# A change to a kernel

A Trainium2 kernel in raw Bass. Each change is traced through the code before it is run; then its result is given, and at the end why.

## The inputs

From the reference program:

~~~python
D_MODEL = 2048
BATCH = 1
SEQ = 256
DEPTH = 1
ATTN_HEAD_DIM = 128
ATTN_HEADS = D_MODEL // ATTN_HEAD_DIM
ATTN_WIDTH = ATTN_HEADS * ATTN_HEAD_DIM
MOBA_BLOCK = 256
MOBA_TOPK = 3
QUERY_CHUNK = 32
SSM_EXPAND = 2
SSM_INNER = SSM_EXPAND * D_MODEL
SSM_HEAD_DIM = 64
SSM_HEADS = SSM_INNER // SSM_HEAD_DIM
SSM_GROUPS = 8
SSM_STATE = 128
SSM_CONV = 4
SSM_CHUNK = 128
SSM_CONV_DIM = SSM_INNER + 2 * SSM_GROUPS * SSM_STATE
N_BRANCHES = 2
D_FF = 4 * D_MODEL
IN_SPLITS = (ATTN_WIDTH, ATTN_WIDTH, ATTN_WIDTH, SSM_INNER, SSM_CONV_DIM, SSM_HEADS, N_BRANCHES * D_MODEL)
IN_COLS = 3 * ATTN_WIDTH + SSM_INNER + SSM_CONV_DIM + SSM_HEADS + N_BRANCHES * D_MODEL
EPS = 1e-6
NEG_INF = -1e30
kernel_name = "hybrid_moba_ssd_gated_block"
_drawn_inputs = setup_inputs
def setup_inputs(seed: int = 0) -> dict:
    key = jax.random.key(seed)
    ks = jax.random.split(key, 18)
    f32 = jnp.float32
    def normal(k, shape, scale):
        return jax.random.normal(k, shape, f32) * scale
    x = normal(ks[0], (BATCH, SEQ, D_MODEL), 1.0)
    mix_norm_w = 1.0 + normal(ks[1], (DEPTH, D_MODEL), 0.02)
    w_in = normal(ks[2], (DEPTH, D_MODEL, IN_COLS), D_MODEL ** -0.5)
    q_norm_w = 1.0 + normal(ks[3], (DEPTH, ATTN_HEAD_DIM), 0.02)
    k_norm_w = 1.0 + normal(ks[4], (DEPTH, ATTN_HEAD_DIM), 0.02)
    conv_w = normal(ks[5], (DEPTH, SSM_CONV, SSM_CONV_DIM), SSM_CONV ** -0.5)
    conv_b = normal(ks[6], (DEPTH, SSM_CONV_DIM), 0.01)
    dt0 = jnp.exp(jax.random.uniform(ks[7], (DEPTH, SSM_HEADS), f32, math.log(1e-3), math.log(1e-1)))
    dt_bias = dt0 + jnp.log(-jnp.expm1(-dt0))
    a_log = jnp.log(jax.random.uniform(ks[8], (DEPTH, SSM_HEADS), f32, 1.0, 16.0))
    d_skip = 1.0 + normal(ks[9], (DEPTH, SSM_HEADS), 0.02)
    ssm_norm_w = 1.0 + normal(ks[10], (DEPTH, SSM_INNER), 0.02)
    w_attn_out = normal(ks[11], (DEPTH, ATTN_WIDTH, D_MODEL), ATTN_WIDTH ** -0.5)
    w_ssm_out = normal(ks[12], (DEPTH, SSM_INNER, D_MODEL), SSM_INNER ** -0.5)
    w_out = normal(ks[13], (DEPTH, D_MODEL, D_MODEL), D_MODEL ** -0.5)
    mlp_norm_w = 1.0 + normal(ks[14], (DEPTH, D_MODEL), 0.02)
    w_up = normal(ks[15], (DEPTH, D_MODEL, D_FF), D_MODEL ** -0.5)
    w_down = normal(ks[16], (DEPTH, D_FF, D_MODEL), D_FF ** -0.5)
    return {"x": x, "mix_norm_w": mix_norm_w, "w_in": w_in, "q_norm_w": q_norm_w, "k_norm_w": k_norm_w,
            "conv_w": conv_w, "conv_b": conv_b, "dt_bias": dt_bias, "a_log": a_log, "d_skip": d_skip,
            "ssm_norm_w": ssm_norm_w, "w_attn_out": w_attn_out, "w_ssm_out": w_ssm_out, "w_out": w_out,
            "mlp_norm_w": mlp_norm_w, "w_up": w_up, "w_down": w_down}
def setup_inputs(seed=0):
    import zlib
    import numpy as np
    out = dict(_drawn_inputs(seed))
    spreads = {}
    factors = {'mix_norm_w': 3.267,
     'q_norm_w': 8.0,
     'k_norm_w': 8.0,
     'conv_b': 7.886,
     'd_skip': 200.0,
     'ssm_norm_w': 16.128,
     'mlp_norm_w': 10.126}
    for name, (base, spread) in spreads.items():
        noise = np.random.default_rng([zlib.crc32(name.encode()), seed]).standard_normal(out[name].shape)
        drawn = base * np.exp(spread * noise) if base else spread * noise
        out[name] = __import__('jax').numpy.asarray(drawn.astype(out[name].dtype))
    for name, factor in factors.items():
        out[name] = (out[name] * factor).astype(out[name].dtype)
    return out
~~~

## The kernel

This version passes the check below. Parts that the changes do not touch are left out, as marked.

~~~python
import concourse.bass as bass
from concourse import mybir
from contextlib import ExitStack
D = 2048
T = 256
P = 128
NTOK = T // P
HD = 128
NH = D // HD
INNER = 2 * D
SHD = 64
SNH = INNER // SHD
# ... lines 13 to 22 left out
COLS = 512
KT = D // P
UK = 2
US = KT // UK
# ... lines 27 to 32 stand in the diff
B_GATE = 40
B_SSM = 44
B_OUT = 52
B_MLP = 56
def build(nc, x, mix_norm_w, w_in, q_norm_w, k_norm_w, conv_w, conv_b, dt_bias, a_log, d_skip, ssm_norm_w,
# ... lines 38 to 48 left out
    with ctx:
        BASE = 16512
        KB = 1024
# ... lines 52 to 55 left out
        raw = [sb(f"raw{s}", "RAW", 4096 * s, [P, UK, COLS]) for s in range(SLOTS)]
        whi = [sb(f"whi{s}", "HI", 4096 * s, [P, UK, COLS], f32r) for s in range(SLOTS)]
        wlo = [sb(f"wlo{s}", "LO", 4096 * s, [P, UK, COLS], f32r) for s in range(SLOTS)]
        xT_hi = sb("xT_hi", "A", 0, [P, KT, T], f32r)
        xT_lo = sb("xT_lo", "A", 16 * KB, [P, KT, T], f32r)
# ... lines 61 to 93 left out
        x_in = sb("x_in", "E", 0, [P, NTOK, D])
# ... lines 95 to 106 left out
        M = sb("M", "W", 0, [P, HG, P])
# ... lines 108 to 170 left out
        rstd2 = small("rstd2", [P, 2])
        assert BASE + at["W"] + woff[0] <= 229344, (woff[0], 229344 - BASE - at["W"])
        dts = [sb(f"dts{i}", "C", 12 * KB + 512 * i, [P, NTOK, SNH]) for i in range(8)]
# ... lines 174 to 180 stand in the diff
            return ctx.enter_context(nc.semaphore(name))
        raw_in = [sem(f"raw_in{s}") for s in range(SLOTS)]
        half_in = sem("half_in")
        half_hi = sem("half_hi")
        half_lo = sem("half_lo")
        hi_ready = sem("hi_ready")
# ... lines 187 to 193 stand in the diff
        blank_ready = sem("blank_ready")
        const_step = sem("const_step")
        const_ready = sem("const_ready")
        mix_loaded = sem("mix_loaded")
        mix_T = sem("mix_T")
        mix_ready = sem("mix_ready")
# ... lines 200 to 206 stand in the diff
        xsq_done = sem("xsq_done")
        xms_done = sem("xms_done")
        rstd1_ready = sem("rstd1_ready")
# ... lines 210 to 330 left out
        def _(sp):
# ... lines 332 to 375 left out
            def x_turn(m, a):
                sp.wait_ge(x_halved, m - 3)
                if m > 4:
                    sp.wait_ge(c_out, m - 4)
                src = x_half_last if m == 11 else x_half
                sp.dma_start_transpose(x_tiles[:, a, :, :], src[:, a, :, :].rearrange("p c t -> p (c t)")) \
                    .then_inc(x_turned, 16)
            def conv_turns(j, s):
                if s in (0, 1) and 2 <= j <= 12:
                    c_turn(j - 2, s)
                if s in (4, 5) and 7 <= j <= 12:
                    x_turn(j - 3, s - 4)
                if s in (2, 3) and j == 13:
                    c_turn(11, s - 2)
                if s in (6, 7) and j == 13:
                    x_turn(10, s - 6)
                if s in (3, 4) and j == 15:
                    x_turn(11, s - 3)
# ... lines 394 to 406 left out
            def load_block(b, w, row0, col0, gate=None, turn=None, conv=None, q=None, k=None, probs=None, m=None, h=None):
                for s in range(SLOTS if isinstance(b, int) and b == 0 else 0, US):
                    sp.wait_ge(lo_ready, US * b + s - SLOTS + 1)
                    src = w[bass.ds(row0 + s * UK * P, UK * P), bass.ds(col0, COLS)]
                    sp.dma_start(raw[s % SLOTS][:, :, :], src.rearrange("(k p) n -> p k n", p=P)) \
                        .then_inc(raw_in[s % SLOTS], 16)
                    if turn is not None and s >= US - 2:
                        r_turn(turn, s - US + 2)
# ... lines 415 to 418 left out
                    if q is not None and s >= US - 2:
                        q_turn(q, s - US + 2)
# ... lines 421 to 429 left out
            for kk in range(UK):
                sp.dma_start(raw[0][:, kk, :], w_in[kk * P:(kk + 1) * P, Q0:Q0 + COLS]) \
                    .then_inc((half_in, raw_in[0])[kk], 16)
            for s in range(1, SLOTS):
                sp.dma_start(raw[s][:, :, :],
                             w_in[s * UK * P:(s + 1) * UK * P, Q0:Q0 + COLS].rearrange("(k p) n -> p k n", p=P)) \
# ... lines 436 to 442 stand in the diff
            sp.wait_ge(dec_exp, 1)
            for c in range(NTOK):
                sp.dma_start(arows[c, :, :, :].rearrange("g h l -> (g h) l"), acumT[0:SNH, c * P:(c + 1) * P]) \
                    .then_inc(arows_stored, 16)
            for g in range(1, 4):
                load_block(B_QKV + 3 * g, w_in, 0, Q0 + g * COLS, k=g - 1, probs={1: 4 * g - 5} if g > 1 else None)
                load_block(B_QKV + 3 * g + 1, w_in, 0, K0 + g * COLS, probs={2: 4 * g - 4, 7: 4 * g - 3})
                load_block(B_QKV + 3 * g + 2, w_in, 0, V0 + g * COLS, q=g, probs={4: 4 * g - 2})
# ... lines 451 to 497 left out
        @block.tensor
        def _(pe):
# ... lines 500 to 531 stand in the diff
                if later(uses):
                    pe.wait_ge(set_free[k], uses)
                for s in range(from_unit, US):
                    if ready:
                        ready(s)
                    pe.wait_ge(hi_ready, US * b + s + 1)
                    pe.wait_ge(lo_ready, US * b + s + 1)
                    sl = s % SLOTS
                    for t in range(NTOK):
                        for kk in range(UK):
                            kt = kt0 + s * UK + kk
                            dst = SETS[k][t][:, :]
                            xh = hi[:, kt, t * P:(t + 1) * P]
                            xl = lo[:, kt, t * P:(t + 1) * P]
                            mm(dst, xh, whi[sl][:, kk, :], start=(s == 0 and kk == 0), stop=False)
                            mm(dst, xh, wlo[sl][:, kk, :], start=False, stop=False)
                            last = mm(dst, xl, whi[sl][:, kk, :], start=False, stop=(s == US - 1 and kk == UK - 1))
                        if first and t == 0 and s == US - 1:
                            last.then_inc(first, 1)
                    last.then_inc(unit_used, 1)
                    for f in (after or {}).get(s, ()):
                        f()
            def keep_clock(n):
                for _ in range(n):
                    mm(ps[1][:, 0:P], blank[:, :], blank[:, :], start=True, stop=True)
            pe.wait_ge(blank_ready, 1)
            keep_clock(4)
# ... lines 559 to 584 stand in the diff
                    if hh == 0:
                        pe.wait_ge(set_free[2], g + 1)
                    if later(n):
                        pe.wait_ge(aT_lo_done, n)
                    mm(ps[7][:, 0:T], v_st[:, 0, hh * HD:(hh + 1) * HD], probT[:, 0:T], start=True, stop=False)
                    mm(ps[7][:, P:T], v_st[:, 1, hh * HD:(hh + 1) * HD], probT[:, T:T + P], start=False,
# ... lines 591 to 603 left out
            def at_scores(n, hh):
                def f():
                    if later(n):
                        pe.wait_ge(biased, n)
                    mm(ps[6][:, 0:T], qT[:, hh, P:T], kT[:, hh, :], start=True, stop=True)
                    mm(ps[6][:, T:T + P], qT[:, hh, 0:P], kT[:, hh, 0:P], start=True, stop=True).then_inc(scores, 1)
                return f
            def par_transposes():
                pe.wait_ge(par_loaded, 16 * 7)
                pe.wait_ge(xT_lo_done, 6)
                nc.tensor.transpose(ps[4][:, 0:CW_C - MLP_C], prow[0:CW_C - MLP_C, 0, :],
                                    ident[0:CW_C - MLP_C, 0:CW_C - MLP_C])
                for i in range(2):
                    last = nc.tensor.transpose(ps[4][:, 128 * (i + 1):128 * (i + 1) + 96], prow[0:96, 1 + i, :],
                                               ident[0:96, 0:96])
                last.then_inc(par_T, 1)
            def dt_matmuls():
                pe.wait_ge(dtw_hi_done, 1)
                pe.wait_ge(dtw_lo_done, 1)
                mm(ps[6][:, 0:T], dtw_hl[:, 0, :], xT_hi[:, 0, :], start=True, stop=False)
                for kt in range(KT):
                    mm(ps[6][0:SNH, 0:T], dtw_hl[:, kt, 0:SNH], xT_lo[:, kt, :], start=False, stop=False)
                for kt in range(1, KT):
                    last = mm(ps[6][:, 0:T], dtw_hl[:, kt, :], xT_hi[:, kt, :], start=False, stop=(kt == KT - 1))
                last.then_inc(dt_mm, 1)
            def dt_transposes():
                pe.wait_ge(dtT_ready, 1)
                for t in range(NTOK):
                    last = transpose(ps[7][:, t * P:(t + 1) * P], dtT[:, t * P:(t + 1) * P])
                last.then_inc(dt_back, 1)
            def decay_matmuls():
                pe.wait_ge(dt_ready, 1)
                pe.wait_ge(mid_ready, 1)
                mm(ps[6][:, 0:SNH], strict[:, :], la[:, 0, :], start=True, stop=True)
                mm(ps[6][:, SNH:2 * SNH], tri[:, :], la[:, 1, :], start=True, stop=True)
                for c in range(NTOK):
                    mm(ps[6][:, (c + 2) * SNH:(c + 3) * SNH], tri_mid[:, :], la[:, c, :], start=True, stop=True)
                for c in range(NTOK):
                    last = mm(ps[6][0:SNH, T + c * P:T + (c + 1) * P], la[:, c, :], tri_mid[:, :], start=True,
# ... lines 643 to 655 stand in the diff
            pe.wait_ge(dec_exp, 1)
            def qkv_group(g):
                a = attention(g - 1)
                stream(B_QKV + 3 * g, 0, g, xT_hi, xT_lo, after=a[0])
                stream(B_QKV + 3 * g + 1, 1, g, xT_hi, xT_lo, after=a[1])
                stream(B_QKV + 3 * g + 2, 2, g, xT_hi, xT_lo, after=a[2])
# ... lines 662 to 665 left out
            stream(B_CONV, 0, 4, xT_hi, xT_lo, after=a[0])
            stream(B_CONV + 1, 1, 4, xT_hi, xT_lo, after=a[1])
            stream(B_CONV + 2, 0, 5, xT_hi, xT_lo, after=a[2])
            stream(B_CONV + 3, 1, 5, xT_hi, xT_lo)
            with pe.Fori(0, 4) as i:
                stream(B_CONV + 4 + 2 * i, 0, 6 + i, xT_hi, xT_lo)
                stream(B_CONV + 5 + 2 * i, 1, 6 + i, xT_hi, xT_lo)
            def ssd_off(n, g):
                def f():
# ... lines 675 to 678 left out
                    mm(ps[7][:, :], cb01[:, :], xd[:, :, :].rearrange("p h d -> p (h d)"), start=True,
                       stop=True).then_inc(off_mm, 1)
                return f
            def ssd_y(n, c, g):
                def f():
# ... lines 684 to 687 left out
                    for hh in range(HG):
                        last = mm(ps[6][:, hh * SHD:(hh + 1) * SHD], M[:, hh, :], xf[:, hh, :], start=True,
                                  stop=True)
                    last.then_inc(y_mm, 1)
                return f
            def ssd_after(n, c, g):
                def seg():
# ... lines 695 to 697 left out
                    mm(ps[6][:, 0:T - c * P], BTg[:, c * P:(c + 1) * P], CTg[:, c * P:T], start=True,
# ... lines 699 to 704 left out
            def ssd_blocks(j):
                b = B_SSD + 4 * j
                stream(b, 0, 10 + 2 * j, xT_hi, xT_lo, after=ssd_after(4 * j, 0, 2 * j))
                stream(b + 1, 1, 10 + 2 * j, xT_hi, xT_lo, after=ssd_after(4 * j + 1, 1, 2 * j))
                stream(b + 2, 0, 11 + 2 * j, xT_hi, xT_lo, after=ssd_after(4 * j + 2, 0, 2 * j + 1))
                stream(b + 3, 1, 11 + 2 * j, aT_hi, aT_lo, after=ssd_after(4 * j + 3, 1, 2 * j + 1))
# ... lines 711 to 713 left out
            with pe.Fori(0, 2) as i:
                for k in range(2):
                    stream(B_GATE + 2 * i + k, k, 18 + i, xT_hi, xT_lo)
            def m_transposes():
                pe.wait_ge(m_ready, 4)
                for c in range(4):
                    for t in range(NTOK):
                        o = (c % 2) * T + t * P
                        last = transpose(ps[4 + c // 2][:, o:o + P], m_st[:, t, c * P:(c + 1) * P])
                last.then_inc(m_T, 1)
            stream(B_SSM, 0, 20, sT_hi, sT_lo, ready=lambda s: pe.wait_ge(sT_lo_done, 2 * s + 2))
            stream(B_SSM + 1, 1, 20, sT_hi, sT_lo, kt0=KT, ready=lambda s: pe.wait_ge(sT_lo_done, KT + 2 * s + 2))
            def ssm_out(j):
                stream(B_SSM + 2 * j, 0, 20 + j, sT_hi, sT_lo)
                stream(B_SSM + 2 * j + 1, 1, 20 + j, sT_hi, sT_lo, kt0=KT)
# ... lines 729 to 731 left out
            def h_transposes(j):
                def f():
# ... lines 734 to 737 left out
                    for c in range(4):
                        for t in range(NTOK):
                            o = (c % 2) * T + t * P
                            last = transpose(ps[ba + c // 2][:, o:o + P],
                                             h[:, t, j * COLS + c * P:j * COLS + (c + 1) * P])
                    last.then_inc(h_T, 1)
# ... lines 744 to 749 left out
            stream(B_OUT, 0, 24, gT_hi, gT_lo, ready=merged_ready, after={2: [m_transposes]})
            for j in range(1, 4):
                stream(B_OUT + j, j % 2, 24 + j // 2, gT_hi, gT_lo, after={2: [h_transposes(2)]} if j == 3 else None)
# ... lines 753 to 757 left out
            def mlp(q):
                b = B_MLP + 8 * q
                for u in range(4):
                    if later(q) or u:
                        stream(b + u, u % 2, 26 + 4 * q + u // 2, hT_hi, hT_lo)
                    else:
                        stream(b, 0, 26, hT_hi, hT_lo, ready=h_ready, after={1: [h_transposes(3)]})
# ... lines 765 to 769 left out
                stream(b + 4, 0, 28 + 4 * q, fT_hi, fT_lo, ready=ff_ready)
                for d in range(1, 4):
                    stream(b + 4 + d, d % 2, 28 + 4 * q + d // 2, fT_hi, fT_lo, first=t0_used if d == 3 else None)
# ... lines 773 to 775 left out
        def _(act):
            A = nc.scalar.activation
            def split(b, s):
                if s >= US:
                    b, s = b + 1, s - US
                act.wait_ge(raw_in[s % SLOTS], 16 * ((US // SLOTS) * b + s // SLOTS + 1))
                if not (isinstance(b, int) and b == 0 and s < SLOTS):
                    act.wait_ge(unit_used, US * b + s - SLOTS + 1)
                A(whi[s % SLOTS][:, :, :], raw[s % SLOTS][:, :, :], ACT.Copy).then_inc(hi_ready, 1)
            def steps(b, work=None, last=False, early=None):
                for s in range(US):
                    for f in (early or {}).get(s, ()):
                        f()
                    if not (last and s + LEAD >= US):
                        split(b, s + LEAD)
                    for f in (work or {}).get(s, ()):
# ... lines 792 to 800 stand in the diff
            act.wait_ge(mix_T, 1)
# ... lines 802 to 826 stand in the diff
            def dtw_round():
                act.wait_ge(dtw_loaded, 16)
                A(dtw_hl[:, :, 0:SNH], dtw[:, :, :], ACT.Copy).then_inc(dtw_hi_done, 1)
# ... lines 830 to 834 left out
            def evac_qk(g, i, st):
                def f():
                    block_done(B_QKV + 3 * g + i)
# ... lines 838 to 841 left out
                    A(st[:, 0, :], SETS[i][0][:, :], ACT.Copy, scale=rstd1[:, 0:1])
                    A(st[:, 1, :], SETS[i][1][:, :], ACT.Copy, scale=rstd1[:, 1:2]).then_inc(set_free[i], 1)
                return f
            def evac_v(g):
                def f():
                    block_done(B_QKV + 3 * g + 2)
                    if later(g):
                        act.wait_ge(pv, 4 * g)
                    A(v_st[:, 0, :], SETS[2][0][:, :], ACT.Copy, scale=rstd1[:, 0:1])
                    A(v_st[:, 1, :], SETS[2][1][:, :], ACT.Copy, scale=rstd1[:, 1:2]).then_inc(set_free[2], 1)
                return f
            def q_halve(g):
                def f():
                    act.wait_ge(qk_normed, 2 * g + 1)
                    if later(g):
                        act.wait_ge(k_turned, 32 * g)
                    A(qk_half[:, :, :, :].rearrange("p a t n -> p a (t n)"),
                      halves(q_st[:, :, :].rearrange("p t n -> p (t n)")), ACT.Copy).then_inc(q_halved, 1)
                return f
            def copy_qT(g):
                def f():
                    act.wait_ge(q_joined, g + 1)
                    act.wait_ge(const_ready, 2)
                    if later(g):
                        act.wait_ge(scores, 4 * g)
                    A(qT[:, :, :], qk_both[:, :, :], ACT.Copy, scale=par[:, QN_C:QN_C + 1]).then_inc(qT_ready, 1)
                return f
            def k_halve(g):
                def f():
                    act.wait_ge(qk_normed, 2 * g + 2)
                    act.wait_ge(q_turned, 32 * g + 32)
                    A(qk_half[:, :, :, :].rearrange("p a t n -> p a (t n)"),
                      halves(k_st[:, :, :].rearrange("p t n -> p (t n)")), ACT.Copy).then_inc(k_halved, 1)
                return f
            def copy_kT(g):
                def f():
                    act.wait_ge(k_joined, g + 1)
                    if later(g):
                        act.wait_ge(scores, 4 * g)
                    A(kT[:, :, :], qk_both[:, :, :], ACT.Copy, scale=par[:, KN_C:KN_C + 1]).then_inc(kT_ready, 1)
# ... lines 882 to 892 left out
                def f():
                    act.wait_ge(normed, 2 * n + 2)
                    if later(n):
                        act.wait_ge(p_turned, 16 * n)
                    A(p_half[:, :, :], halves(prob[:, :]), ACT.Copy).then_inc(p_halved, 1)
                return f
            def at_hi(n):
                def f():
                    act.wait_ge(pv, n + 1)
                    A(aT_hi[:, bass.ds(n, 1), :].rearrange("p a t -> p (a t)"), ps[7][:, 0:T], ACT.Copy) \
                        .then_inc(aT_hi_done, 1)
# ... lines 904 to 935 left out
                A(eac[:, :], ps[6][:, SNH:2 * SNH], ACT.Exp).then_inc(dec_exp, 1)
            def add(d, step, f):
# ... lines 938 to 944 stand in the diff
                a = attention(4 * g - 4)
                add(a[0], 0, copy_kT(g - 1))
                steps(B_QKV + 3 * g, add(a[0], 7, evac_qk(g, 0, q_st)))
                add(a[1], 5, q_halve(g))
                steps(B_QKV + 3 * g + 1, add(a[1], 7, evac_qk(g, 1, k_st)))
                add(a[2], 4, k_halve(g))
                add(a[2], 5, copy_qT(g))
                steps(B_QKV + 3 * g + 2, add(a[2], 7, evac_v(g)))
# ... lines 953 to 955 left out
            def conv_evac(m, k):
                def f():
                    block_done(B_CONV + m)
                    if later(m):
                        act.wait_ge(c_halved, m)
                    A(c_st[:, 0, :], SETS[k][0][:, :], ACT.Copy, scale=rstd1[:, 0:1])
                    A(c_st[:, 1, :], SETS[k][1][:, :], ACT.Copy, scale=rstd1[:, 1:2]).then_inc(set_free[k], 1)
                return f
            def c_halve(m, k, staged):
                def f():
                    act.wait_ge(set_free[k], staged)
                    if later(m):
                        act.wait_ge(c_turned, 32 * m)
                    A(c_half[:, :, :, :].rearrange("p a t n -> p a (t n)"),
                      halves(c_st[:, :, :].rearrange("p t n -> p (t n)")), ACT.Copy).then_inc(c_halved, 1)
# ... lines 971 to 985 left out
                def f():
                    act.wait_ge(c_tap, 12 * m + 12)
                    A(dst, cacc[:, :, :], ACT.Silu).then_inc(c_silu, 1)
# ... lines 989 to 1022 left out
                def f():
                    act.wait_ge(seg_done, n + 1)
                    A(M[:, :, :], M[:, :, :], ACT.Exp).then_inc(dec_done, 1)
                return f
            def z_sigmoid(b, g):
                def f():
# ... lines 1029 to 1032 left out
                    for t in range(NTOK):
                        A(zs[:, t, :], SETS[0][t][:, :], ACT.Sigmoid, scale=rstd1[:, t:t + 1]).then_inc(z_sig, 1)
                return f
            def agate(b, j):
                def f():
                    block_done(b)
                    for t in range(NTOK):
                        i = A(merged[:, t, bass.ds(j * COLS, COLS)], SETS[1][t][:, :], ACT.Sigmoid,
                              scale=rstd1[:, t:t + 1])
                    i.then_inc(set_free[1], 1)
# ... lines 1043 to 1069 left out
            def sgate_evac(b, k, j):
                def f():
                    block_done(b)
                    for t in range(NTOK):
                        i = A(sgate[:, t, bass.ds(j * COLS, COLS)], SETS[k][t][:, :], ACT.Sigmoid,
                              scale=rstd1[:, t:t + 1])
                    i.then_inc(set_free[k], 1)
# ... lines 1077 to 1088 left out
            def s_hi(G):
                def f():
                    act.wait_ge(y_joined, G + 1)
                    for c in range(4):
                        kt = 4 * G + c
                        A(sT_hi[:, kt, :], yT[:, c, :], ACT.Copy,
                          scale=par[:, SSM_C + kt:SSM_C + kt + 1]).then_inc(sT_hi_done, 1)
# ... lines 1096 to 1100 left out
            def half_evac(j):
                def f():
# ... lines 1103 to 1108 left out
                    for t in range(NTOK):
                        i = A(s_half[:, t, :], SETS[0][t][:, :], ACT.Copy)
# ... lines 1111 to 1113 left out
                def f():
                    act.wait_ge(m_ready, j + 1)
                    if later(j):
                        act.wait_ge(m_turned, 32 * j)
                    A(m_half[:, :, :, :].rearrange("p a t n -> p a (t n)"),
                      halves(m_st[:, :, :].rearrange("p t n -> p (t n)")), ACT.Copy).then_inc(m_halved, 1)
                return f
            def g_hi(j):
                def f():
                    act.wait_ge(m_joined, j + 1)
                    A(gT_hi[:, bass.ds(4 * j, 4), :], mT[:, :, :], ACT.Copy).then_inc(gT_hi_done, 1)
# ... lines 1125 to 1138 left out
                def f():
                    act.wait_ge(set_free[j % 2], 25 + j // 2)
                    act.wait_ge(h_sq, 2 * j)
                    for t in range(NTOK):
                        A(zs[:, t, :], h[:, t, j * COLS:(j + 1) * COLS], ACT.Square,
                          accum_out=hss[:, t, j:j + 1]).then_inc(h_sq, 1)
# ... lines 1145 to 1156 left out
            def h_hi_joined(j):
                def f():
                    act.wait_ge(h_joined, j + 1)
                    for c in range(4):
                        kt = 4 * j + c
                        A(hT_hi[:, kt, :], mT[:, c, :], ACT.Copy,
                          scale=par[:, MLP_C + kt:MLP_C + kt + 1]).then_inc(hT_hi_done, 1)
                return f
            def h_hi(j):
                def f():
                    act.wait_ge(h_T, j - 1)
                    ba = 6 if j % 2 == 0 else 4
                    for c in range(4):
                        kt = 4 * j + c
                        A(hT_hi[:, kt, :], ps[ba + c // 2][:, (c % 2) * T:(c % 2 + 1) * T], ACT.Copy,
                          scale=par[:, MLP_C + kt:MLP_C + kt + 1]).then_inc(hT_hi_done, 1)
# ... lines 1173 to 1177 left out
            def relu(b, k, n):
                def f():
# ... lines 1180 to 1184 left out
                    for t in range(NTOK):
                        i = A(r_st[:, t, :], SETS[k][t][:, :], ACT.Relu, scale=rstd2[:, t:t + 1])
# ... lines 1187 to 1189 left out
                def f():
                    act.wait_ge(r_ready, n + 1)
                    if later(n):
                        act.wait_ge(r_turned, 32 * n)
                    A(r_half[:, :, :, :].rearrange("p a t n -> p a (t n)"),
                      halves(r_st[:, :, :].rearrange("p t n -> p (t n)")), ACT.Copy).then_inc(r_halved, 1)
                return f
            def f_hi(n, u):
                def f():
                    act.wait_ge(f_joined, n + 1)
                    A(fT_hi[:, 4 * u:4 * u + 4, :], f_st[:, :, :], ACT.Copy).then_inc(fT_hi_done, 1)
                return f
            def mlp(q, end=False):
# ... lines 1203 to 1212 left out
                for d in range(1, 4):
                    steps(b + 4 + d, last=end and d == 3)
# ... lines 1215 to 1219 left out
        def _(dve):
            V = nc.vector
            def split(b, s):
                if s >= US:
                    b, s = b + 1, s - US
                dve.wait_ge(hi_ready, US * b + s + 1)
                V.tensor_tensor(wlo[s % SLOTS][:, :, :], raw[s % SLOTS][:, :, :], fp(whi[s % SLOTS][:, :, :]),
                                ALU.subtract).then_inc(lo_ready, 1)
            def steps(b, work=None, last=False, early=None):
                for s in range(US):
                    for f in (early or {}).get(s, ()):
                        f()
                    if not (last and s + LEAD >= US):
                        split(b, s + LEAD)
                    for f in (work or {}).get(s, ()):
                        f()
            def block_done(b):
                dve.wait_ge(unit_used, US * b + US)
# ... lines 1238 to 1260 stand in the diff
                    .then_inc(dtw_lo_done, 1)
            def x_mean():
                dve.wait_ge(xsq_done, 2)
# ... lines 1264 to 1315 left out
                def f():
                    n = 2 * g + i
                    dve.wait_ge(qk_rstd, n + 1)
                    v = st[:, :, :].rearrange("p t (h d) -> p (t h) d", d=HD)
                    V.tensor_tensor(v, v, over(rqk[:, :], 2, HD), ALU.mult).then_inc(qk_normed, 1)
# ... lines 1321 to 1377 left out
                def f():
                    dve.wait_ge(aT_hi_done, n + 1)
                    V.tensor_tensor(aT_lo[:, bass.ds(n, 1), :].rearrange("p a t -> p (a t)"), ps[7][:, 0:T],
                                    fp(aT_hi[:, bass.ds(n, 1), :].rearrange("p a t -> p (a t)")),
                                    ALU.subtract).then_inc(aT_lo_done, 1)
# ... lines 1383 to 1392 left out
                    put(5 * hh + 2, at_norm(n0 + hh))
                    put(5 * hh + 8, at_lo(n0 + hh))
                return a
# ... lines 1396 to 1402 stand in the diff
                a = attention(4 * g - 4, g - 1)
                add(a[1], 1, qk_sums(g, 0))
# ... lines 1405 to 1409 left out
                for i in range(3):
                    steps(B_QKV + 3 * g + i, a[i])
# ... lines 1412 to 1483 left out
                def f():
                    dve.wait_ge(cbm_done, n + 1)
                    dve.wait_ge(dec_done, n + 1)
                    V.tensor_tensor(M[:, :, :], M[:, :, :], over(cbm[:, :], 1, HG), ALU.mult) \
                        .then_inc(M_ready, 1)
# ... lines 1489 to 1503 left out
            def z_gate(g):
                def f():
                    for t in range(NTOK):
                        dve.wait_ge(z_sig, 2 * g + 2)
                        i = V.scalar_tensor_tensor(zs[:, t, :], SETS[0][t][:, :], rstd1[:, t:t + 1], zs[:, t, :],
                                                   ALU.mult, ALU.mult)
                    i.then_inc(set_free[0], 1)
                return f
            def y_gated(g, k):
                def f():
                    dve.wait_ge(y_done, g + 1)
                    dve.wait_ge(set_free[0], 11 + g)
                    v = xs[:, bass.ds(g, 1), :, :].rearrange("p a t n -> p (a t) n")
                    V.tensor_tensor(v, v, zs[:, :, :], ALU.mult).then_inc(yz_done, 1)
# ... lines 1518 to 1529 left out
            def merge_attn(b, j):
                def f():
                    block_done(b)
                    dve.wait_ge(set_free[1], 11 + 2 * j)
                    for t in range(NTOK):
                        v = merged[:, t, bass.ds(j * COLS, COLS)]
                        i = V.tensor_tensor(v, v, SETS[1][t][:, :], ALU.mult)
# ... lines 1537 to 1570 left out
            def s_lo(G):
                def f():
                    for c in range(4):
                        kt = 4 * G + c
                        dve.wait_ge(sT_hi_done, kt + 1)
                        V.scalar_tensor_tensor(sT_lo[:, kt, :], yT[:, c, :], par[:, SSM_C + kt:SSM_C + kt + 1],
                                               fp(sT_hi[:, kt, :]), ALU.mult, ALU.subtract).then_inc(sT_lo_done, 1)
# ... lines 1578 to 1606 left out
                def f():
                    dve.wait_ge(gT_hi_done, j + 1)
                    V.tensor_tensor(gT_lo[:, bass.ds(4 * j, 4), :], mT[:, :, :], fp(gT_hi[:, bass.ds(4 * j, 4), :]),
                                    ALU.subtract).then_inc(gT_lo_done, 1)
# ... lines 1611 to 1641 left out
            def h_lo_joined(j):
                def f():
                    for c in range(4):
                        kt = 4 * j + c
                        dve.wait_ge(hT_hi_done, H_DONE[j] + c + 1)
                        V.scalar_tensor_tensor(hT_lo[:, kt, :], mT[:, c, :], par[:, MLP_C + kt:MLP_C + kt + 1],
                                               fp(hT_hi[:, kt, :]), ALU.mult, ALU.subtract).then_inc(hT_lo_done, 1)
                return f
            def h_lo(j):
                def f():
                    ba = 6 if j % 2 == 0 else 4
                    for half in range(2):
                        dve.wait_ge(hT_hi_done, H_DONE[j] + 2 * half + 2)
                        for cc in range(2):
                            kt = 4 * j + 2 * half + cc
                            V.scalar_tensor_tensor(hT_lo[:, kt, :], ps[ba + half][:, cc * T:(cc + 1) * T],
                                                   par[:, MLP_C + kt:MLP_C + kt + 1], fp(hT_hi[:, kt, :]),
# ... lines 1659 to 1670 left out
                def f():
                    dve.wait_ge(set_free[1], 28 + 4 * q)
                    V.tensor_tensor(r_st[:, :, :], r_st[:, :, :], r_st[:, :, :], ALU.mult).then_inc(r_ready, 1)
# ... lines 1674 to 1685 left out
                def f():
                    dve.wait_ge(fT_hi_done, n + 1)
                    V.tensor_tensor(fT_lo[:, 4 * u:4 * u + 4, :], f_st[:, :, :], fp(fT_hi[:, 4 * u:4 * u + 4, :]),
                                    ALU.subtract).then_inc(fT_lo_done, 1)
                return f
            def h_down(q, d, last=False):
                def f():
                    if last:
                        dve.wait_ge(t0_used, 4)
                        v = h[:, 0, d * COLS:(d + 1) * COLS]
                        V.tensor_tensor(v, v, SETS[d % 2][0][:, :], ALU.add).then_inc(last_tile0, 1)
                        block_done(B_MLP + 8 * q + 4 + d)
                        v = h[:, 1, d * COLS:d * COLS + T]
                        V.tensor_tensor(v, v, SETS[d % 2][1][:, 0:T], ALU.add).then_inc(last_tile1, 1)
                        v = h[:, 1, d * COLS + T:(d + 1) * COLS]
                        V.tensor_tensor(v, v, SETS[d % 2][1][:, T:2 * T], ALU.add).then_inc(set_free[d % 2], 1)
                        return
                    block_done(B_MLP + 8 * q + 4 + d)
                    for t in range(NTOK):
                        v = h[:, t, d * COLS:(d + 1) * COLS]
                        i = V.tensor_tensor(v, v, SETS[d % 2][t][:, :], ALU.add)
                    i.then_inc(set_free[d % 2], 1)
                return f
            def mlp(q, end=False):
# ... lines 1710 to 1719 left out
                for d in range(1, 4):
                    steps(b + 4 + d, {7: [h_down(q, d, end and d == 3)]}, last=end and d == 3)
# ... lines 1722 to 1726 left out
        def _(pool):
            G = nc.gpsimd
# ... lines 1729 to 1752 left out
            def load_params():
# ... lines 1754 to 1759 left out
                for i in range(2):
                    pool.dma_start(prow[0:96, 1 + i, :],
                                  conv_w[0, 2 * i:2 * i + 2, :].rearrange("k (a b) -> (k a) b", b=P)) \
# ... lines 1763 to 1768 stand in the diff
            G.tensor_tensor(rstd1[:, :], xss[:, :], neghalf[:, 0:2], ALU.pow).then_inc(rstd1_ready, 1)
            pool.wait_ge(par_ready, 1)
            G.tensor_scalar(par[:, QN_C:QN_C + 1], par[:, QN_C:QN_C + 1], HD ** -0.5, None, ALU.mult) \
# ... lines 1772 to 1864 left out
~~~

## The check

Each version is built for the chip and then run in the instruction-level simulator with its race detector on. The run must end, and the outputs must be finite and agree with the reference within bounds. A version can fail by a data race, a semaphore race, a deadlock, NaN or inf, wrong values, a read of memory that it has not written, or a refusal by the build. The simulator fills memory that was never written with NaN and refuses most reads of bytes that still belong to an earlier tile.

## Change 1, to the kernel above

~~~diff
--- before.py
+++ after.py
@@ -27,6 +27,7 @@
 SLOTS = 4
 LEAD = 3
 XLEAD = 2
+HIGH_FIRST = 4
 B_QKV = 0
 B_CONV = 12
 B_SSD = 24
@@ -174,7 +175,7 @@
         xjunk = [sb(f"xjunk{t}", "B", 8 * KB * t, [P, D]) for t in range(NTOK)]
         X_BANK = [6, 7, 4, 5, 2, 3, 6, 7]
         def x_bank(i, kk):
-            return 3 if (i, kk) == (0, 1) else X_BANK[i]
+            return (3, 2)[i] if i < 2 and kk else X_BANK[i]
         ps = [ctx.enter_context(nc.psum_tensor(f"ps{i}", [P, 512], f32)) for i in range(8)]
         SETS = [(ps[0], ps[1]), (ps[2], ps[3]), (ps[4], ps[5])]
         def sem(name):
@@ -187,7 +188,7 @@
         lo_ready = sem("lo_ready")
         unit_used = sem("unit_used")
         set_free = [sem(f"set_free{k}") for k in range(3)]
-        x_loaded = [sem(f"x_loaded{c}") for c in range(5)]
+        x_loaded = [sem(f"x_loaded{c}") for c in range(4)]
         par_loaded = sem("par_loaded")
         row_loaded = sem("row_loaded")
         dtw_loaded = sem("dtw_loaded")
@@ -200,7 +201,6 @@
         par_T = sem("par_T")
         par_ready = sem("par_ready")
         x_first = sem("x_first")
-        x_T_first = sem("x_T_first")
         x_T = sem("x_T")
         xT_hi_done = sem("xT_hi_done")
         xT_lo_done = sem("xT_lo_done")
@@ -436,7 +436,7 @@
                     .then_inc(raw_in[s], 16)
                 sp.dma_start(x_in[:, :, s * COLS:(s + 1) * COLS],
                              x[:, s * COLS:(s + 1) * COLS].rearrange("(t p) n -> p t n", p=P)) \
-                    .then_inc(x_loaded[s + 1], 16)
+                    .then_inc(x_loaded[s], 16)
             load_block(B_QKV, w_in, 0, Q0)
             load_block(B_QKV + 1, w_in, 0, K0)
             load_block(B_QKV + 2, w_in, 0, V0, q=0)
@@ -500,32 +500,32 @@
             mm = nc.tensor.matmul
             def transpose(dst, src):
                 return nc.tensor.transpose(dst, src, ident[:, :])
-            def first_unit(hi, lo, between):
+            def first_unit(hi, lo):
                 for kk in range(UK):
-                    pe.wait_ge(xT_lo_done, kk + 1)
+                    pe.wait_ge(xT_hi_done, kk + 1)
                     pe.wait_ge((half_hi, hi_ready)[kk], 1)
                     for t in range(NTOK):
                         mm(SETS[0][t][:, :], hi[:, kk, t * P:(t + 1) * P], whi[0][:, kk, :], start=(kk == 0), stop=False)
+                    pe.wait_ge(xT_lo_done, kk + 1)
+                    for t in range(NTOK):
                         mm(SETS[0][t][:, :], lo[:, kk, t * P:(t + 1) * P], whi[0][:, kk, :], start=False, stop=False)
-                    if kk == 0:
-                        between()
                     pe.wait_ge((half_lo, lo_ready)[kk], 1)
                     for t in range(NTOK):
                         last = mm(SETS[0][t][:, :], hi[:, kk, t * P:(t + 1) * P], wlo[0][:, kk, :], start=False,
                                   stop=False)
                 last.then_inc(unit_used, 1)
-            def second_unit(hi, lo):
-                pe.wait_ge(xT_lo_done, 4)
-                pe.wait_ge(hi_ready, 2)
+            def unit_high_first(s, hi, lo):
+                pe.wait_ge(xT_lo_done, 2 * s + 2)
+                pe.wait_ge(hi_ready, s + 1)
                 for t in range(NTOK):
                     for kk in range(UK):
                         for part in (hi, lo):
-                            mm(SETS[0][t][:, :], part[:, UK + kk, t * P:(t + 1) * P], whi[1][:, kk, :], start=False,
+                            mm(SETS[0][t][:, :], part[:, s * UK + kk, t * P:(t + 1) * P], whi[s][:, kk, :], start=False,
                                stop=False)
-                pe.wait_ge(lo_ready, 2)
+                pe.wait_ge(lo_ready, s + 1)
                 for t in range(NTOK):
                     for kk in range(UK):
-                        last = mm(SETS[0][t][:, :], hi[:, UK + kk, t * P:(t + 1) * P], wlo[1][:, kk, :], start=False,
+                        last = mm(SETS[0][t][:, :], hi[:, s * UK + kk, t * P:(t + 1) * P], wlo[s][:, kk, :], start=False,
                                   stop=False)
                 last.then_inc(unit_used, 1)
             def stream(b, k, uses, hi, lo, kt0=0, ready=None, after=None, first=None, from_unit=0):
@@ -559,26 +559,30 @@
             pe.wait_ge(const_ready, 1)
             pe.wait_ge(mix_loaded, 16)
             nc.tensor.transpose(ps[0][:, 0:KT], prow[0:KT, 3, :], ident[0:KT, 0:KT]).then_inc(mix_T, 1)
+            def x_turn(i, kk, t):
+                kt = 2 * i + kk
+                return transpose(ps[x_bank(i, kk)][:, kk * T + t * P:kk * T + (t + 1) * P],
+                                 x_in[:, t, kt * P:(kt + 1) * P])
             def x_transposes(i):
                 def f():
-                    if i:
-                        pe.wait_ge(x_loaded[i if i < 2 else i // 2 + 1], 16)
+                    pe.wait_ge(x_loaded[i // 2], 16)
                     if i >= 5:
                         pe.wait_ge(xT_lo_done, 2 * max(i - 5, 1))
                     for kk in range(2):
-                        if i == 0:
-                            pe.wait_ge((x_first, x_loaded[0])[kk], 16)
                         for t in range(NTOK):
-                            kt = 2 * i + kk
-                            last = transpose(ps[x_bank(i, kk)][:, kk * T + t * P:kk * T + (t + 1) * P],
-                                             x_in[:, t, kt * P:(kt + 1) * P])
-                        if i == 0 and kk == 0:
-                            last.then_inc(x_T_first, 1)
-                            keep_clock(3)
+                            last = x_turn(i, kk, t)
                     last.then_inc(x_T, 1)
                 return f
-            x_transposes(0)()
-            keep_clock(1)
+            keep_clock(2)
+            for t in range(NTOK):
+                pe.wait_ge((x_first, x_loaded[0])[t], 16)
+                for i in range(2):
+                    for kk in range(2):
+                        last = x_turn(i, kk, t)
+                    if t:
+                        last.then_inc(x_T, 1)
+                if t == 0:
+                    keep_clock(4)
             def at_pv(n, hh, g):
                 def f():
                     pe.wait_ge(probT_ready, n + 1)
@@ -643,13 +647,14 @@
                               stop=True)
                 last.then_inc(dec_mm, 1)
             pe.wait_ge(mix_ready, 1)
-            first_unit(xT_hi, xT_lo, x_transposes(1))
-            x_transposes(XLEAD)()
-            second_unit(xT_hi, xT_lo)
-            x_transposes(XLEAD + 1)()
-            a = {s: [x_transposes(XLEAD + s)] for s in range(2, US - XLEAD)}
+            first_unit(xT_hi, xT_lo)
+            for s in range(1, HIGH_FIRST):
+                x_transposes(XLEAD + s - 1)()
+                unit_high_first(s, xT_hi, xT_lo)
+            x_transposes(XLEAD + HIGH_FIRST - 1)()
+            a = {s: [x_transposes(XLEAD + s)] for s in range(HIGH_FIRST, US - XLEAD)}
             a[6] = [par_transposes]
-            stream(B_QKV, 0, 0, xT_hi, xT_lo, ready=lambda s: pe.wait_ge(xT_lo_done, 2 * s + 2), after=a, from_unit=2)
+            stream(B_QKV, 0, 0, xT_hi, xT_lo, ready=lambda s: pe.wait_ge(xT_lo_done, 2 * s + 2), after=a, from_unit=HIGH_FIRST)
             stream(B_QKV + 1, 1, 0, xT_hi, xT_lo, after={0: [dt_matmuls], 1: [dt_transposes]})
             pe.wait_ge(par_ready, 1)
             stream(B_QKV + 2, 2, 0, xT_hi, xT_lo, after={1: [decay_matmuls]})
@@ -792,9 +797,8 @@
                         f()
             def block_done(b):
                 act.wait_ge(unit_used, US * b + US)
-            for c0, n, landed in ((0, P, x_first), (P, P, x_loaded[0]), (T, T, x_loaded[1])):
-                act.dma_start(x_in[:, :, c0:c0 + n],
-                              x[:, c0:c0 + n].rearrange("(t p) n -> p t n", p=P)).then_inc(landed, 16)
+            for t in range(NTOK):
+                act.dma_start(x_in[:, t, 0:COLS], x[t * P:(t + 1) * P, 0:COLS]).then_inc((x_first, x_loaded[0])[t], 16)
             act.wait_ge(const_ready, 1)
             act.wait_ge(const_ready, 1)
             A(gss[:, :], ident[:, 0:2], ACT.Copy)
@@ -802,25 +806,22 @@
             A(par[:, 0:KT], ps[0][:, 0:KT], ACT.Copy).then_inc(mix_ready, 1)
             act.wait_ge(mix_ready, 1)
             def x_hi(i):
-                def f(kks=(0, 1)):
-                    if i or 1 in kks:
-                        act.wait_ge(x_T, i + 1)
-                    else:
-                        act.wait_ge(x_T_first, 1)
-                    for kk in kks:
+                def f():
+                    act.wait_ge(x_T, i + 1)
+                    for kk in range(2):
                         kt = 2 * i + kk
                         A(xT_hi[:, kt, :], ps[x_bank(i, kk)][:, kk * T:(kk + 1) * T], ACT.Copy,
                           scale=par[:, MIX_C + kt:MIX_C + kt + 1]).then_inc(xT_hi_done, 1)
                 return f
-            x_hi(0)((0,))
             act.wait_ge(half_in, 16)
             A(whi[0][:, 0, :], raw[0][:, 0, :], ACT.Copy).then_inc(half_hi, 1)
-            x_hi(0)((1,))
+            x_hi(0)()
             act.wait_ge(raw_in[0], 16)
             A(whi[0][:, 1, :], raw[0][:, 1, :], ACT.Copy).then_inc(hi_ready, 1)
             x_hi(1)()
-            for i in range(1, LEAD):
-                split(0, i)
+            x_hi(2)()
+            act.wait_ge(hi_ready, 2)
+            split(0, 2)
             def x_squares():
                 for t in range(NTOK):
                     A(xjunk[t][:, :], x_in[:, t, :], ACT.Square, accum_out=xss[:, t:t + 1]).then_inc(xsq_done, 1)
@@ -938,7 +939,7 @@
                 d.setdefault(step, []).append(f)
                 return d
             w = {5: [dtw_round], 6: [x_squares], 7: [par_copy, evac_qk(0, 0, q_st)]}
-            steps(B_QKV, w, early={s: [x_hi(XLEAD + s)] for s in range(US - XLEAD)})
+            steps(B_QKV, w, early={s: [x_hi(XLEAD + s)] for s in range(1, US - XLEAD)})
             steps(B_QKV + 1, {1: [dtT_copy], 2: [dt_chain], 6: [q_halve(0)], 7: [evac_qk(0, 1, k_st)]})
             steps(B_QKV + 2, {1: [dec_chain], 4: [k_halve(0)], 5: [copy_qT(0)], 7: [evac_v(0)]})
             def qkv_group(g):
@@ -1238,23 +1239,23 @@
             V.memset(blank[:, :], 0.0).then_inc(blank_ready, 1)
             dve.wait_ge(mix_ready, 1)
             def x_lo(i):
-                def f(kks=(0, 1)):
-                    for kk in kks:
+                def f():
+                    for kk in range(2):
                         kt = 2 * i + kk
-                        dve.wait_ge(xT_hi_done, 2 * i + 2 if i else kk + 1)
+                        dve.wait_ge(xT_hi_done, 2 * i + kk + 1 if i < 2 else 2 * i + 2)
                         V.scalar_tensor_tensor(xT_lo[:, kt, :], ps[x_bank(i, kk)][:, kk * T:(kk + 1) * T],
                                                par[:, MIX_C + kt:MIX_C + kt + 1], fp(xT_hi[:, kt, :]), ALU.mult,
                                                ALU.subtract).then_inc(xT_lo_done, 1)
                 return f
-            x_lo(0)((0,))
             dve.wait_ge(half_hi, 1)
             V.tensor_tensor(wlo[0][:, 0, :], raw[0][:, 0, :], fp(whi[0][:, 0, :]), ALU.subtract).then_inc(half_lo, 1)
-            x_lo(0)((1,))
+            x_lo(0)()
             dve.wait_ge(hi_ready, 1)
             V.tensor_tensor(wlo[0][:, 1, :], raw[0][:, 1, :], fp(whi[0][:, 1, :]), ALU.subtract).then_inc(lo_ready, 1)
             x_lo(1)()
-            for i in range(1, LEAD):
-                split(0, i)
+            split(0, 1)
+            x_lo(2)()
+            split(0, 2)
             def dtw_rest():
                 dve.wait_ge(dtw_hi_done, 1)
                 V.tensor_tensor(dtw_hl[:, :, SNH:2 * SNH], dtw[:, :, :], fp(dtw_hl[:, :, 0:SNH]), ALU.subtract) \
@@ -1396,7 +1397,7 @@
             def add(d, step, f):
                 d.setdefault(step, []).append(f)
                 return d
-            steps(B_QKV, {5: [dtw_rest], 6: [x_mean]}, early={s: [x_lo(XLEAD + s)] for s in range(US - XLEAD)})
+            steps(B_QKV, {5: [dtw_rest], 6: [x_mean]}, early={s: [x_lo(XLEAD + s)] for s in range(1, US - XLEAD)})
             steps(B_QKV + 1, {2: [dt_chain], 4: [qk_sums(0, 0)], 5: [qk_norm(0, 0, q_st)]})
             steps(B_QKV + 2, {1: [qk_sums(0, 1)], 2: [dec_chain], 3: [qk_norm(0, 1, k_st), q_join(0)], 7: [k_join(0)]})
             def qkv_group(g):
@@ -1763,6 +1764,9 @@
                         .then_inc(par_loaded, 16)
                 for w, dst in ((dt_bias, dbias), (a_log, alog), (d_skip, dskip)):
                     pool.dma_start(dst[:, :], w[0].partition_broadcast(P)).then_inc(row_loaded, 16)
+            pool.wait_ge(raw_in[1], 16)
+            pool.wait_ge(hi_ready, 1)
+            G.tensor_copy(whi[1][:, :, :], raw[1][:, :, :]).then_inc(hi_ready, 1)
             pool.wait_ge(x_T, 5)
             load_params()
             pool.wait_ge(xms_done, 1)
~~~

### Trace

1. Hunks in order.
- `HIGH_FIRST = 4` is new.
- `x_bank`: (0,1) goes to ps[3], (1,1) to ps[2]; (0,0) stays ps[6], (1,0) ps[7].
- `x_loaded` shrinks to 4 semaphores; `x_T_first` goes.
- SP: x columns s*512 now increment `x_loaded[s]`, s = 1..3.
- PE: `first_unit` splits its xT waits; `second_unit` becomes `unit_high_first(s)`.
- PE: pairs 0 and 1 are transposed by token tile; `x_transposes` waits on `x_loaded[i // 2]`.
- PE: units 1..3 run high-first, `stream` starts at unit 4.
- ACT: two x loads `x_in[:, t, 0:512]` on `x_first`, `x_loaded[0]`.
- ACT: prologue reordered, `split(0, 1)` removed, `x_hi(2)` moved up; `early` starts at 1.
- DVE: `x_lo` waits per kk for i < 2; prologue reordered; `early` starts at 1.
- Pool: new `G.tensor_copy(whi[1], raw[1])` incrementing `hi_ready`.

2. x loads. Pair i covers columns 256i..256i+255. Pairs 0 and 1 lie in 0..511: tile 0 waits `x_first` 16, tile 1 `x_loaded[0]` 16, one DMA each. Pairs 2,3 wait `x_loaded[1]` (512..1023), pairs 4,5 `[2]`, pairs 6,7 `[3]`. All 16 kt are covered. `x_squares` follows `x_hi(7)` on ACT, whose wait `x_T >= 8` sits behind all these loads.

3. `x_T` counts. The prologue increments only at t = 1, once for i = 0 and once for i = 1, so 1 means pair 0 is complete on both tiles, 2 means pair 1. Pairs 2,3,4 are issued in the loop s = 1..3, pair 5 after it, pairs 6,7 by `a = {4, 5}`. The total is 8, in pair order, matching `act.wait_ge(x_T, i + 1)`. The Trainium skill, PSUM — Partial Sum Buffer, states that matmuls start and complete in program order, so the increment on the last transpose covers the earlier ones.

4. Banks in the prologue. After `x_T` = 1 ACT reads ps[6] and ps[3] while PE still writes pair 1 into ps[7] and ps[2]: four distinct banks. DVE reads (0,0) in ps[6] at `xT_hi_done >= 1` while ACT reads ps[3]; for pair 1, DVE reads ps[7] at 3 while ACT reads ps[2]. For i >= 2 both halves share a bank and the wait stays `2 * i + 2`. No two engines meet.

5. Bank reuse. The same page warns that a different address in one bank still collides, so each reuse needs a wait.
- Pair 2 to ps[4], pair 3 to ps[5]: first use.
- Pair 4 to ps[2], last read by `x_lo(1)` kk = 1 (count 4). It is issued at s = 3, after `unit_high_first(2)` waited `xT_lo_done >= 6`.
- Pair 5 to ps[3], read at count 2; waits 2 and follows the wait for 8.
- Pair 6 to ps[6] (count 1), pair 7 to ps[7] (count 3): waits 2 and 4.
- `par_transposes` into ps[4] waits 6, the end of pair 2.
Every reuse is covered.

6. ps[0] and ps[1]. `first_unit` follows `pe.wait_ge(mix_ready, 1)`, so ACT's read of ps[0] is over. All `keep_clock` calls (ps[1], `start=True`) precede `first_unit`, whose kk = 0 matmul starts each bank. Unit 0 accumulates hi·whi, lo·whi, hi·wlo for kt 0,1. The hi matmul waits `xT_hi_done >= kk + 1`, the lo one `xT_lo_done >= kk + 1`. Units 1..3 use kt 2..7 with slots 1..3 (s < SLOTS, so `whi[s]` equals `s % SLOTS`); `stream` covers kt 8..15 and sets the stop. `unit_used` gets 1 + 3 + 4 = 8 as before.

7. `hi_ready` now has two producers. Can a wait be met by the wrong one? Increment 1: ACT, whi[0][:,1]. Pool waits `hi_ready >= 1`, then gives increment 2. ACT's next increment is `split(0, 2)`, behind `act.wait_ge(hi_ready, 2)`; ACT has given only one by then, so 2 can only be Pool's. Increment 3 is unit 2, increment 4 is `split(0, 3)` at step 0. The meaning "value s + 1 is unit s" is kept for `unit_high_first` and DVE `split`. The chain is strict.

8. Slot 1 hazards. Pool reads raw[1] after `raw_in[1] >= 16`. DVE's `split(0, 1)` reads raw[1] after `hi_ready >= 2`, which descends from that wait. SP refills raw[1] for unit 5 after `lo_ready >= 2`, the DVE subtraction that follows Pool's completion. ACT rewrites whi[1] in `split(0, 5)` after `raw_in[1] >= 32` and `unit_used >= 2`. Closed by those waits.

9. Deadlock walk. PE transposes pairs 0,1 (needs `const_ready`, x loads). ACT: half copy, `x_hi(0)`, whi[0] second half, `x_hi(1)`, then `x_hi(2)` waits `x_T >= 3`, which follows `first_unit`. `first_unit` needs `half_hi`, `half_lo`, `xT_hi_done` 2, `xT_lo_done` 2, `hi_ready` 1, `lo_ready` 1, all issued before that ACT wait. Unit 1 needs `xT_lo_done` 4, `hi_ready` 2 (Pool), `lo_ready` 2: none needs `x_T` 3. Unit 2 needs `x_lo(2)` and both `split(0, 2)`: available once `x_T` is 3. Step 0 does `split(0, 3)`; step 1 does `x_hi(3)` (`x_T` 4, issued before unit 2), so unit 3 gets `xT_lo_done` 8. `split(0, 4)` needs `unit_used` 1. Step 2: `x_hi(4)` at `x_T` 5, issued before unit 3. Steps 3..5 take pairs 5..7, issued after units 3, 4, 5; `split(0, 6)` needs 3 units, `split(0, 7)` 4. No cycle. Pool's code ahead of the new lines (1729 to 1752) is left out; the new waits depend only on SP and ACT's prologue, which needs `const_ready`, and Pool's following wait `x_T >= 5` now correctly comes after its copy.

10. Legality of the Pool copy. Both operands are SBUF, 128 partitions, 2×512 elements; no PSUM. Each Q7 core reads and writes its own partitions. The source is fp32, the destination `f32r`. On f32r the Trainium skill states that a DMA into it casts; on a GpSimd engine copy into it the skill does not say. Both value cases can be followed. If the copy rounds, wlo[1] = raw − whi as on the ACT path. If it copies the bits, wlo[1] is zero and the PE takes the unrounded weight; at worst the low bits of 256 of 2048 rows are lost for 512 Q columns, a small error confined to one unit.

11. Removed waits. `x_T_first` is replaced by `x_T >= 1`. ACT's `raw_in[1] >= 16` moved to Pool. ACT's `x_hi(0)` reads `par` after `mix_ready`, unchanged. `xT_hi_done` and `xT_lo_done` still total 16, in kt order.

12. Weighing. No race, miscount or cycle shows in the printed lines. The riskiest new access is Pool's write of whi[1] on the shared `hi_ready`; it is closed by `pool.wait_ge(hi_ready, 1)` before it and `act.wait_ge(hi_ready, 2)` after it. The open risk is a build refusal of the f32r output on GpSimd, which nothing printed decides. The forecast is a pass.

Verdict before the run: it passes the check (chance of passing: 72 in 100).

### Result

The version passed the check. It also gave the right result on a Trainium2 chip.

## Why change 1 passed

A near version failed with a data race:

~~~text
PsumBankConflict: PSUM bank conflict (core 0): DVE READ(ps7) and the earlier Activation READ(ps7) both use PSUM bank 7, partitions 0-31, and nothing orders them: the earlier instruction is Activation instruction #10 and engine DVE is only synchronized with Activation instructions through #9.
Prior Instruction I-10434 : ACT Activation out=[dt.float32r@xT_hi_61_set+768:[[4096, 128], [1, 256]]] in=[dt.float32@ps7_set+256:[[512, 128], [1, 256]], 0, dt.float32@par_140_set+3:[[306, 128], [1, 1]], 0] func=ActivationFunctionType.Copy  update:S[xT_hi_done]++1
[cut]
~~~

From that version to this one:

~~~diff
--- before.py
+++ after.py
@@ -176,5 +176,5 @@
         X_BANK = [6, 7, 4, 5, 2, 3, 6, 7]
         def x_bank(i, kk):
-            return 3 if (i, kk) == (0, 1) else X_BANK[i]
+            return (3, 2)[i] if i < 2 and kk else X_BANK[i]
         ps = [ctx.enter_context(nc.psum_tensor(f"ps{i}", [P, 512], f32)) for i in range(8)]
         SETS = [(ps[0], ps[1]), (ps[2], ps[3]), (ps[4], ps[5])]
@@ -1243,5 +1243,5 @@
                     for kk in range(2):
                         kt = 2 * i + kk
-                        dve.wait_ge(xT_hi_done, 2 * i + kk + 1)
+                        dve.wait_ge(xT_hi_done, 2 * i + kk + 1 if i < 2 else 2 * i + 2)
                         V.scalar_tensor_tensor(xT_lo[:, kt, :], ps[x_bank(i, kk)][:, kk * T:(kk + 1) * T],
                                                par[:, MIX_C + kt:MIX_C + kt + 1], fp(xT_hi[:, kt, :]), ALU.mult,
~~~

The tightest place is the ACT and DVE readers of the x transposes in PSUM. The deciding rule comes from the Trainium skill, PSUM — Partial Sum Buffer: two engines on one bank and quadrant collide even when both only read and the columns are disjoint. The message applies the same rule.

In the near version (1,0) and (1,1) both lay in `X_BANK[1]` = ps[7], and `x_lo` waited `2 * i + kk + 1`. DVE's read of kt 2 passed at `xT_hi_done` 3 while ACT could still read `ps7_set+256` for kt 3 (`xT_hi_61_set+768` = 3 × 256, increment 4). The DVE instruction is not printed; the kt 2 read is the likely one, being one ACT instruction short (#9 against #10).

Two lines keep this version right. `(3, 2)[i] if i < 2 and kk` moves (1,1) to ps[2], so the early wait is safe for pairs 0 and 1. `else 2 * i + 2` holds DVE until both ACT reads are over for pairs 2 to 7, whose halves share a bank; without it pair 2 in ps[4] would likely conflict too (not run). The kernel before the change kept pair 1 in ps[7] under `2 * i + 2 if i else kk + 1`, a wait for 4.

The trace in hindsight. Step 4 decided it: it placed DVE on ps[7] at count 3 while ACT reads ps[2], and kept `2 * i + 2` for shared banks, the exact pair of lines the near version lacked. Steps 5 and 7 closed bank reuse and the second producer of `hi_ready`. Step 12 ranked the Pool copy as riskiest, while the failure on record lies in step 4's place. Step 9 rested partly on left-out Pool lines; step 10's error estimate was a guess. The result settles both: the run ends, the build accepts the `f32r` output on GpSimd, and the values were right in the simulator and in the chip run. Whether that copy rounds stays unshown.

To carry over. When a wait is loosened so that DVE reads one half of a PSUM result while ACT still reads the other half, list the bank of each half for every loop index. The early wait is safe only where the halves lie in different banks or different quadrants, since reads of disjoint columns in one bank and quadrant also conflict.
